# A change to a kernel

A Trainium2 kernel in raw Bass. Each change is traced through the code before it is run; then its result is given, and at the end why.

## The inputs

From the reference program:

~~~python
D_MODEL = 2048
BATCH = 1
SEQ = 256
DEPTH = 1
PLE_DIM = 256
MIX_WIDTH = D_MODEL
HG_KEY = 128
HG_VAL = 128
HG_WIDTH = MIX_WIDTH // 2
HG_HEADS = HG_WIDTH // HG_KEY
ATT_HEAD_DIM = 128
ATT_WIDTH = MIX_WIDTH - HG_WIDTH
ATT_HEADS = ATT_WIDTH // ATT_HEAD_DIM
DILATED_BRANCHES = ((128, 1), (512, 4), (2048, 16))
ATT_BLOCK = 128
CHUNK = 64
D_FF = 5632
CONV_WIDTH = 3
EPS = 1e-6
IN_SIZES = (HG_WIDTH, HG_WIDTH, HG_WIDTH, HG_WIDTH, ATT_WIDTH, ATT_WIDTH, ATT_WIDTH)
IN_COLS = sum(IN_SIZES)
Q_BLOCK = 128
MIX_WIDTH_2 = D_MODEL
DIFF_HEADS = 4
DIFF_QK_DIM = 128
DIFF_V_DIM = 2 * DIFF_QK_DIM
DIFF_WIDTH = DIFF_HEADS * DIFF_V_DIM
GMLP_CHUNK = 128
GMLP_GROUPS = 8
GMLP_GROUP_DIM = 128
GMLP_WIDTH = GMLP_GROUPS * GMLP_GROUP_DIM
IN_DIM = 3 * DIFF_HEADS * 2 * DIFF_QK_DIM // 2 * 2 // 2 * 1 + 0
IN_DIM = 2 * (DIFF_HEADS * 2 * DIFF_QK_DIM) + DIFF_WIDTH + 2 * GMLP_WIDTH
NUM_BUCKETS = 32
MAX_DISTANCE = 128
FFN_HIDDEN = ((8 * D_MODEL // 3 + 255) // 256) * 256
def setup_inputs(seed=0):
    out = dict(first_inputs(seed))
    for name, value in second_inputs(seed + 1).items():
        if name != "x":
            out[name + "_2"] = value
    return out
def setup_inputs(seed=0):
    import zlib
    import numpy as np
    out = dict(_drawn_inputs(seed))
    spreads = {}
    factors = {'conv_b': 2.922,
     'ffn_norm_g_2': 2.906,
     'lambda_q1_2': 5.532,
     'lambda_k2_2': 64.0,
     'subln_g_2': 3.622,
     'gmlp_ln_g_2': 5.632,
     'gmlp_ln_b_2': 23.254,
     'gmlp_b_2': 4.703}
    for name, (base, spread) in spreads.items():
        noise = np.random.default_rng([zlib.crc32(name.encode()), seed]).standard_normal(out[name].shape)
        drawn = base * np.exp(spread * noise) if base else spread * noise
        out[name] = __import__('jax').numpy.asarray(drawn.astype(out[name].dtype))
    for name, factor in factors.items():
        out[name] = (out[name] * factor).astype(out[name].dtype)
    return out
~~~

## The kernel

This version passes the check below. Parts that the changes do not touch are left out, as marked.

~~~python
import itertools
from contextlib import ExitStack
import concourse.bass as bass
import numpy as np
from concourse import mybir
ALU = mybir.AluOpType
ACT = mybir.ActivationFunctionType
AX = mybir.AxisListType
F32 = mybir.dt.float32
F32R = mybir.dt.float32r
U32 = mybir.dt.uint32
P = 128
S = 256
D = 2048
KT = D // P
# ... lines 16 to 18 left out
HH = 8
# ... lines 20 to 22 left out
OUT_ORDER = (2, 3, 0, 1)
IN1_ORDER = (1, 0, 4, 5, 6, 2, 3)
# ... lines 25 to 34 stand in the diff
H_AFTER = {"out1": "up", "down1": "pg1", "pg1": "in2", "out2": "glu", "down2": "pg2", "pg2": "out"}
# ... lines 36 to 42 stand in the diff
LOG_SPLIT = 2.0 ** -63
LAM_INIT = 0.8 - 0.6 * float(np.exp(-0.3 * 0))
PHASES = [("in1", 7, 8, 4), ("out1", 2, 8, 4), ("pe1", 1, 2, 1), ("up", 11, 8, 4), ("down1", 1, 22, 11),
          ("down1b", 1, 22, 11), ("pe2", 1, 2, 1), ("pg1", 2, 8, 4), ("in2", 5, 8, 4), ("out2", 2, 8, 4),
          ("glu", 11, 8, 4), ("down2", 1, 22, 11), ("down2b", 1, 22, 11), ("pg2", 2, 8, 4)]
OUT_PIECES = [(0, 0, 1024), (0, 1024, 1024), (1, 0, 512), (1, 512, 512), (1, 1024, 512)]
FIRST_HALVES = 5
RAW = 4
# ... lines 51 to 55 left out
def bucket_runs():
    half, exact = BUCKETS // 2, BUCKETS // 4
# ... lines 58 to 65 left out
def stream_plan():
    plan, chunk, group, used = {}, 0, 0, [0] * RAW
    last = [None] * RAW
    for name, iters, body, per in PHASES:
# ... lines 70 to 75 left out
                    back[min(i, 1)][j] = min(back[min(i, 1)][j], c - last[j % RAW])
                last[j % RAW] = c
# ... lines 78 to 84 stand in the diff
    plan = stream_plan()
    ctx = ExitStack()
    with ctx:
# ... lines 88 to 90 left out
        def sem(name):
            if name not in sems:
                sems[name] = ctx.enter_context(nc.semaphore(name))
            return sems[name]
# ... lines 95 to 107 left out
        scale = sb("scale", [P, S])
# ... lines 109 to 119 left out
        tok = sb("tok", [P, 90])
        lb = sb("lb", [P, 4 * HH])
        ps = ctx.enter_context(nc.psum_tensor("ps", [P, 8, 512], F32))
# ... lines 123 to 125 left out
        turned_dram = nc.dram_tensor("turned_rows", (P, 1024), F32, kind="Internal").ap()
        bias_dram = nc.dram_tensor("bias_rows", (4, 512), F32, kind="Internal").ap()
        skewed_dram = nc.dram_tensor("skewed_bias_rows", (4, P, S + P), F32, kind="Internal").ap()
        col = {}
        at = 0
        for rows in ROW_TILES:
# ... lines 132 to 136 left out
        def gw(a, n):
            return g_work[:, a:a + n]
# ... lines 139 to 142 left out
        def tiles(ap):
            return ap.rearrange("p (k t) -> p k t", t=S)
        def over_tokens(c, n):
            return c.rearrange("p (k o) -> p k o", o=1).broadcast_to([P, n, S])
        def over_tiles(row, n):
            return row.rearrange("p (o t) -> p o t", o=1).broadcast_to([P, n, S])
# ... lines 149 to 177 left out
        h_turned = {"in2": xw(4096, 1024), "glu": gw(14336, 1024), "pg2": xw(6144, 1024)}
        h_staged = {"in2": xw(5120, 1024), "glu": gw(15360, 1024), "pg2": xw(7168, 1024)}
# ... lines 180 to 185 stand in the diff
        pe_rows = {ph: [back[:, 1024 * n:1024 * (n + 1)] for n in range(4)] for ph, back in pe_back.items()}
        def row_tile(r):
            return gw(5888, P) if r == 0 else rows_in[:, r - 1, :]
        def row_quad(rows, q):
            return rows[:, :, 512 * q:512 * (q + 1)]
        def halves_of(ap):
            return ap.rearrange("p (a c) -> p a c", a=2)
        def block_columns(turned, a):
            return turned.rearrange("p (j a k r) -> p a k j r", j=4, a=2, r=32)[:, a]
        def staged_half(blocks, a):
            return blocks.rearrange("p (i a k r) -> p a k i r", i=4, a=2, r=32)[:, a]
# ... lines 197 to 202 left out
        def in_blocks(ap):
            return ap.rearrange("p k (i r) -> p k i r", r=32)
# ... lines 205 to 218 left out
        factor_u = [xw(4608 + 1024 * n, 1024) for n in range(2)]
# ... lines 220 to 225 left out
        d0 = xw(0, 1024).rearrange("p (n k) -> p n k", n=8)
        d1 = xw(1024, 2048).rearrange("p (n k) -> p n k", n=8)
        def row_source(name):
            src = t["conv_w"][0, int(name[-1])] if name[:-1] == "conv_w" else \
# ... lines 230 to 239 left out
        def iterations(eng, ph, body, peel=0, unroll=False, tail=0):
# ... lines 241 to 253 left out
        def positions(by_chunk):
            return {j: steps({c // 8: f for c, f in by_chunk.items() if c % 8 == j}) for j in range(8)}
# ... lines 256 to 258 left out
        def _(sp):
# ... lines 260 to 271 left out
            def columns(ph, mats, width, kts=KT, at=None, order=None, peel=0, column=None, after=None):
                def body(i):
                    for j in range(plan[ph]["body"]):
                        if at and j in at:
                            at[j](i)
                        if ph == "in1" and isinstance(i, int) and i == 0 and j < RAW:
                            continue
                        gr, q = divmod(j, kts // 4)
                        w = mats[gr]
                        if order:
                            q = order[q]
                        load(ph, i, j, weight(w[0], 4 * q, 4, (column(i) if column else i * width) + w[1], 512), peel > 0)
                    if after:
                        after(i)
                iterations(sp, ph, body, peel=peel, unroll=order is not None)
# ... lines 287 to 318 left out
            def block_column(dram, j):
                return bass.AP(dram.tensor, dram.offset + 256 * j, [[1024, 32], [32 * 1024, 4], [1, 256]])
            def block_rows(ap, j):
                return ap[32 * j:32 * (j + 1), :].rearrange("p (i m) -> p i m", i=4)
            def put_queries(n):
                def put(i):
                    if i == 3 + n // 2:
                        sp.wait_ge(sem("blocks_turned"), n + 1)
                        if n:
                            sp.wait_ge(sem("blocks_loaded"), 64 * n)
                        sp.dma_start(up_turned_dram, query_turned).then_inc(sem("blocks_stored"), 16)
                return put
            def take_queries(n):
                def take(i):
                    if i == 3 + n // 2:
                        sp.wait_ge(sem("blocks_stored"), 16 * (n + 1))
                        if n >= 2:
                            sp.wait_ge(sem("queries_ordered"), n - 1)
                        for j in range(4):
                            sp.dma_start(block_rows(query_blocks[n], j), block_column(up_turned_dram, j)).then_inc(sem("blocks_loaded"), 16)
                return take
            def both(f, g):
                return lambda i: (f(i), g(i))
# ... lines 342 to 352 left out
                    sp.wait_ge(sem("chunks_multiplied"), plan["pg2"]["chunk"])
# ... lines 354 to 372 left out
                sp.wait_ge(sem("chunks_multiplied"), plan["down1"]["chunk"])
# ... lines 374 to 378 left out
                sp.wait_ge(sem("blocks_turned"), n + BEFORE_GLU)
                sp.dma_start(turned_dram, block_turned).then_inc(sem("blocks_stored"), 16)
            def take_blocks(n):
                sp.wait_ge(sem("blocks_stored"), n * 16 + 16 * BEFORE_GLU)
                for j in range(4):
                    sp.dma_start(block_rows(staged, j), block_column(turned_dram, j)).then_inc(sem("blocks_loaded"), 16)
            def put_up_blocks(i, gr):
                sp.wait_ge(sem("blocks_turned"), i * 2 + (gr + 1 + IN1_TURNS))
                sp.dma_start(up_turned_dram, up_block_turned).then_inc(sem("blocks_stored"), 16)
            def take_up_blocks(i, gr):
                sp.wait_ge(sem("blocks_stored"), i * 32 + (16 * gr + 16 + 16 * IN1_TURNS))
                for j in range(4):
                    sp.dma_start(block_rows(up_staged, j), block_column(up_turned_dram, j)).then_inc(sem("blocks_loaded"), 16)
# ... lines 392 to 407 left out
                sp.wait_ge(sem("blocks_turned"), n + 1)
                sp.wait_ge(sem("blocks_loaded"), 64 * n)
                sp.dma_start(up_turned_dram, h_turned[ph]).then_inc(sem("blocks_stored"), 16)
            def take_h_blocks(ph, q):
                sp.wait_ge(sem("blocks_stored"), 16 * (h_block_no(ph, q) + 1))
                if q:
                    sp.wait_ge(sem("factor_ready"), FACTOR[ph] + q)
                for j in range(4):
                    sp.dma_start(block_rows(h_staged[ph], j), block_column(up_turned_dram, j)).then_inc(sem("blocks_loaded"), 16)
# ... lines 417 to 434 left out
            columns("pg1", [(t["w_pg"][0], 0), (t["w_pg"][0], 512)], 1024,
                    peel=1,
# ... lines 437 to 450 left out
            def put_ws(i):
# ... lines 452 to 454 left out
            def take_ws(i):
                if i == 1:
# ... lines 457 to 463 stand in the diff
                        5: at_step(1, lambda: put_h_blocks("glu", 1)), 6: at_step(1, lambda: take_h_blocks("glu", 1))})
            columns("glu", [(t["ffn_w1_2"][0], 0), (t["ffn_w3_2"][0], 0)], 512, peel=2,
                    at={6: earlier(put_blocks), 7: earlier(take_blocks)})
            w = t["ffn_w2_2"][0]
            columns("down2", [(w, 0), (w, 512)], 1024, kts=FT,
# ... lines 469 to 480 left out
        def bank(n, k=1):
            return ps[:, n:n + k, :].rearrange("p b c -> p (b c)")
# ... lines 483 to 499 left out
        def _(pool):
# ... lines 501 to 517 left out
            for l in range(7):
                m = 64 >> l
                for a in range(2):
                    half = level_mask[:, l, a, :].rearrange("p (b m) -> p b m", m=m)
# ... lines 522 to 560 left out
        def _(act):
# ... lines 562 to 570 left out
                    act.wait_ge(sem("chunks_multiplied"), c - SPLIT + 1)
# ... lines 572 to 577 left out
                    act.wait_ge(sem("chunks_multiplied"), c - SPLIT + 1)
# ... lines 579 to 592 left out
                act.wait_ge(sem("half_multiplied"), half)
                A(o[:, 0:512], bank(2 * gr), ACT.Square, accum_out=sum_at(name, 0, n)).then_inc(sem("mixed_squared"), 1)
                act.wait_ge(sem("chunks_multiplied"), chunks)
# ... lines 596 to 614 left out
                act.wait_ge(sem("blocks_loaded"), 64 * (h_block_no(ph, q) + 1))
# ... lines 616 to 691 left out
                act.wait_ge(sem("banks_read"), 2)
                A(z[:, 2048:4096], z[:, 2048:4096], ACT.Sigmoid).then_inc(sem("f_sigmoid"), 1)
            def query_silu():
                act.wait_ge(sem("banks_read"), 4)
# ... lines 696 to 704 left out
                act.wait_ge(sem("chunks_multiplied"), 8 * IN1_ROWS + 4 * no + 4)
                for a in range(2):
                    last = A(gw(dst + 1024 * a + 512 * gr, 512), bank(2 * gr + a), f, scale=tok[:, 4 + a:5 + a])
                last.then_inc(sem("rows_read"), 1)
# ... lines 709 to 712 left out
                act.wait_ge(sem("blocks_loaded"), 64 * (n + 1))
                for a in range(2):
                    last = A(in_blocks(tiles(gw(8192 + 1024 * n, 1024))[:, :, a * P:(a + 1) * P]), staged_half(query_blocks[n], a), ACT.Copy)
                last.then_inc(sem("queries_ordered"), 1)
            def query_evacuation(no):
                act.wait_ge(sem("chunks_multiplied"), 8 * IN1_ROWS + 4 * no + 4)
                if no:
                    act.wait_ge(sem("blocks_turned"), no)
                for a in range(2):
                    last = A(query_rows[:, a, :], bank(2 * (no % 2) + a), ACT.Copy, scale=tok[:, 4 + a:5 + a])
                last.then_inc(sem("rows_read"), 1)
# ... lines 724 to 787 left out
            def done(ph, i, j):
                return chunk_no(ph, i, j) + 1
# ... lines 790 to 797 left out
                    act.wait_ge(sem("chunks_multiplied"), chunk_no(ph, 0, n // 2) + 1)
# ... lines 799 to 804 left out
                7: steps({0: lambda: mixed_square("out1", 1, 1, done("out1", 0, 7), HALVES["out1"] + 2)})})
# ... lines 806 to 823 left out
                act.wait_ge(sem("chunks_multiplied"), done("up", i, 4 * gr + 3))
# ... lines 825 to 828 left out
                    act.wait_ge(sem("blocks_turned"), i * 2 + (gr + IN1_TURNS))
# ... lines 830 to 833 left out
                act.wait_ge(sem("blocks_loaded"), i * 128 + (64 * gr + 64 + 64 * IN1_TURNS))
# ... lines 835 to 839 left out
            def affine(ph, gr):
                def f(i):
# ... lines 842 to 844 left out
                    for n in range(4):
                        c = i * 4 + (44 * gr + n)
                        A(ff_out[gr][:, n, :], ff_sum[gr][:, n, :], ACT.Identity,
                          bias=cols[:, bass.ds(c + col["conv_b"], 1)],
                          scale=cols[:, bass.ds(c + col["conv_w2"], 1)]).then_inc(sem(f"{ph}_tap{gr}"), 1)
# ... lines 850 to 854 left out
                act.wait_ge(sem("chunks_multiplied"), done("glu", i, 3))
# ... lines 856 to 862 left out
                act.wait_ge(sem("blocks_loaded"), i * 64 + 64 * (BEFORE_GLU + 1))
# ... lines 864 to 880 left out
            stream("up", {0: lambda i: (first(lambda: token_roots("up"))(i), earlier(affine("up", 0))(i), earlier(product_high_stored, 2)(i)),
                          2: earlier(second_values), 3: lambda i: (up_evacuation(i, 0), earlier(gelu_gate)(i)),
                          7: lambda i: (up_columns(i, 0), up_evacuation(i, 1))},
                   peel=2, started=True)
# ... lines 885 to 910 left out
            def sigmoid(ph, n):
                act.wait_ge(sem("chunks_multiplied"), done(ph, n // 2, 4 * (n % 2) + 3))
# ... lines 913 to 915 left out
            stream("pg1", unroll=True, started=True, late=True, at={
                0: steps({1: lambda: (row_squares("in2", 1), staged_high("in2", 0))}),
                3: lambda i: sigmoid("pg1", 2 * i),
                4: lambda i: (row_squares("in2", 2 * i), steps({1: lambda: staged_high("in2", 1)})(i)),
                5: steps({1: lambda: turned_high("in2", 2)}),
# ... lines 921 to 928 stand in the diff
                last.then_inc(sem("rows_read"), 1)
            def diff_values(gr):
                act.wait_ge(sem("chunks_multiplied"), done("in2", 3, 4 * gr + 3))
                for a in range(2):
                    last = A(gw(4096 + 1024 * a + 512 * gr, 512), bank(2 * gr + a), ACT.Copy,
                             scale=tok[:, NORMS["in2"] + 12 + a:NORMS["in2"] + 13 + a])
                last.then_inc(sem("rows_read"), 1)
            def gate_variance():
                act.wait_ge(sem("vg_mean"), 1)
                for a in range(2):
                    A(gw(6144 + 1024 * a, 1024), gw(8192 + 1024 * a, 1024), ACT.Square, bias=stat[:, 60 + a:61 + a],
                      accum_out=tok[:, a:a + 1]).then_inc(sem("vg_squared"), 1)
                act.wait_ge(sem("vg_squared"), 2)
                A(tok[:, 2:4], tok[:, 0:2], ACT.Sqrt, bias=eps[:, 0:1], scale=1.0 / 1024).then_inc(sem("vg_rooted"), 1)
            def map_exponentials(n, rows):
                act.wait_ge(sem("diff_max"), n)
                for k in range(8):
# ... lines 946 to 952 stand in the diff
                high_part(g, 2 + gr, tiles(factor_u[gr]))
            def map_copies():
                act.wait_ge(sem("diff_transposed"), 1)
                A(xw(3072, 1536), bank(4, 3), ACT.Copy).then_inc(sem("diff_probs_copied"), 1)
            def diff_squares():
# ... lines 958 to 962 left out
                A(stat[:, 48:56], stat[:, 48:56], ACT.Sqrt, bias=eps[:, 0:1], scale=1.0 / 256).then_inc(sem("diff_rooted"), 1)
            def diff_high(q):
                act.wait_ge(sem("diff_turned"), q + 1)
                for k in range(4):
                    last = A(g[:, 4 * q + k, 0:S], bank(4 + 2 * q, 2)[:, k * S:(k + 1) * S], ACT.Copy,
                             scale=c_of("subln_g_2", k % 2, 1))
                last.then_inc(sem("factor_high"), 1)
# ... lines 970 to 981 stand in the diff
                37: lambda: diff_high(0),
                38: lambda: diff_high(1),
                39: lambda: factor_high(0)}))
            stream("out2", unroll=True, at={
                0: steps({0: lambda: (factor_gelu(1), factor_high(1)), 1: lambda: row_squares("glu", 1)}),
                3: steps({1: lambda: staged_high("glu", 1)}),
                4: lambda i: row_squares("glu", 2 * i),
                5: steps({1: lambda: turned_high("glu", 2)}),
                7: steps({0: lambda: staged_high("glu", 0)})})
# ... lines 991 to 999 left out
            def last_turned_high():
                act.wait_ge(sem("factor_ready"), FACTOR["pg2"] + 3)
# ... lines 1002 to 1006 left out
                7: steps({0: lambda: sigmoid("pg2", 1)})})
            act.wait_ge(sem("h_ready"), H_READY["out"] + 2)
            def last_sigmoid(a):
                A(sigmoids["pg2"][1][:, 512 * a:512 * (a + 1)], bank(2 + a), ACT.Sigmoid).then_inc(sem("last_sigmoid"), 1)
# ... lines 1011 to 1019 left out
            act.wait_ge(sem("half_multiplied"), HALVES["pg2"] + 4)
# ... lines 1021 to 1024 left out
            act.wait_ge(sem("chunks_multiplied"), done("pg2", 1, 7))
# ... lines 1026 to 1033 left out
        def _(pe):
# ... lines 1035 to 1049 left out
                pe.wait_ge(sem("scale_diagonal"), SPREAD[ph])
# ... lines 1051 to 1057 left out
                pe.wait_ge(sem("banks_read"), plan[ph]["group"])
# ... lines 1059 to 1082 left out
            def rows_done(ph, n):
                if ph == "in2":
                    pe.wait_ge(sem("sigmoid_done"), n)
            def group_free(ph, i, gr):
                first_groups = plan[ph]["group"]
                if ph == "in1":
# ... lines 1089 to 1091 left out
                    elif n >= 2 * IN1_ROWS + 2:
                        pe.wait_ge(sem("rows_read"), n - 2 * IN1_ROWS - 1)
                    elif n:
                        pe.wait_ge(sem("banks_read"), n - 1)
                elif ph == "out1":
                    if i == 0:
                        pe.wait_ge(sem("rows_read"), 9 + gr)
# ... lines 1099 to 1104 left out
                elif ph == "down1":
                    pe.wait_ge(sem("up_rows"), plan["up"]["iters"] * 2 + (gr - 1))
# ... lines 1107 to 1113 left out
                elif ph == "down2b":
                    pe.wait_ge(sem("h_ready"), H_READY["pg2"] + gr + 1)
                elif ph in ("pg1", "pg2") and i:
                    pe.wait_ge(sem("sigmoid_done"), 4 * (ph == "pg2") + gr + 1)
                elif ph == "pg1":
                    pe.wait_ge(sem("pe_read"), 7 + gr)
                elif ph == "pg2":
                    pe.wait_ge(sem("h_ready"), H_READY["pg2"] + 3 + gr)
                elif ph == "out2" and i:
# ... lines 1123 to 1136 stand in the diff
                    lo = w_lo[j % SPLIT][:, :].rearrange("p (k n) -> p k n", k=4)
                    for k in range(k0, k0 + n):
# ... lines 1139 to 1144 left out
                part_of(j0 + 1, 0, 2, 2).then_inc(sem("half_multiplied"), 1)
                part_of(j0, 1, 0, 4).then_inc(sem("chunks_multiplied"), 1)
                part_of(j0 + 1, 1, 0, 4).then_inc(sem("chunks_multiplied"), 1)
            def stream(ph, x, ready=None, order=None, at=None, middle=None, tail=0, peel=0, unroll=False, inside=None):
# ... lines 1149 to 1151 left out
                def body(i):
                    for j in range(pl["body"]):
# ... lines 1154 to 1167 left out
                        hi = w_hi[j % SPLIT][:, :].rearrange("p (k n) -> p k n", k=4)
# ... lines 1169 to 1175 stand in the diff
                            for k in range(4):
# ... lines 1177 to 1186 left out
                            last.then_inc(sem("chunks_multiplied"), 1)
# ... lines 1188 to 1192 left out
                        for n in range(4):
                            if n == 2 and middle and j in middle:
                                middle[j](i)
                            if begun and inside and (j, n) in inside:
# ... lines 1197 to 1206 stand in the diff
                                continue
                            if rows and n % 2 == 0:
# ... lines 1209 to 1211 left out
                                    last.then_inc(sem("half_multiplied"), 1)
# ... lines 1213 to 1217 left out
                        last.then_inc(sem("chunks_multiplied"), 1)
                iterations(pe, ph, body, peel=1 if ph in SPREAD else peel, tail=tail, unroll=unroll or ph == "in2")
            def embedding(ph, after, turned):
                no = int(ph[-1])
                pe.wait_ge(sem("p_ready"), no)
                for j in range(2):
# ... lines 1224 to 1239 left out
                    last.then_inc(sem("chunks_multiplied"), 1)
# ... lines 1241 to 1298 left out
            def last_queries(keys, zq, zk, b, n0, done):
                for n in range(4):
                    last = mm(bank(b, 2)[:, n * S:(n + 1) * S], in_order(zq, n0 + n, 1), keys(zk, n0 + n, 2), start=True, stop=True)
                last.then_inc(sem(done), 1)
            def first_queries(keys, zq, zk, b, done):
                for n in range(HH):
                    last = mm(bank(b, 2)[:, n * P:(n + 1) * P], in_order(zq, n, 0), keys(zk, n, 0), start=True, stop=True)
                last.then_inc(sem(done), 1)
            def attention_scores(n):
                if n < 2:
                    pe.wait_ge(sem("blocks_loaded"), 64 * (3 + n))
                if n == 0:
                    pe.wait_ge(sem("queries_ordered"), 2)
# ... lines 1312 to 1318 left out
            def turn_probabilities(n):
# ... lines 1320 to 1328 left out
                for k in range(8):
                    src = p0[:, k, :] if n == 2 else p1[:, k, n * P:(n + 1) * P]
# ... lines 1331 to 1334 left out
                pe.wait_ge(sem("rows_read"), 6)
# ... lines 1336 to 1342 left out
            def recurrent_rows():
                pe.wait_ge(sem("factor_ready"), FACTOR["out1"] + 2)
                pe.wait_ge(sem("level_merged"), 8)
                pe.wait_ge(sem("rows_read"), 8)
# ... lines 1347 to 1375 left out
            stream("out1", g, ("factor_ready", FACTOR["out1"]), order=(4, 5, 0, 1), unroll=True,
                   middle={0: steps({0: lambda: turn_recurrent(0)})},
                   at={1: steps({0: lambda: turn_recurrent(1)}), 4: steps({0: lambda: transpose_p("out1", 1)})})
            embedding("pe1", 3, "up")
            stream("up", xa, ("factor_ready", FACTOR["up"]), peel=1,
                   inside={(0, 2): lambda: turn("up", 2), (1, 0): lambda: turn("up", 3)})
            stream("down1", g, ("up_low", 0), unroll=True, at={9: lambda i: transpose_p("down1", 2)})
            stream("down1b", g, ("up_low", 0), unroll=True)
            embedding("pe2", 7, "pg1")
# ... lines 1385 to 1398 stand in the diff
                    hd = n % 4
                    src = d0[:, 2 * hd, :] if n < 4 else d1[:, 2 * hd, (n // 4 - 1) * P:(n // 4) * P]
                    last = nc.tensor.transpose(bank(4, 3)[:, n * P:(n + 1) * P], src, ident[:, :])
                last.then_inc(sem("diff_transposed"), 1)
            def spatial():
# ... lines 1404 to 1409 left out
                                  start=True, stop=True)
# ... lines 1411 to 1417 stand in the diff
                    mm(o0, ptd[:, hd, :], in2_tok[:, 0, hd, :], start=True, stop=True)
# ... lines 1419 to 1421 left out
            def turn_diff():
                pe.wait_ge(sem("diff_normed"), 1)
                for q in range(2):
                    for k in range(4):
                        for a in range(2):
                            last = nc.tensor.transpose(bank(4 + 2 * q, 2)[:, k * S + a * P:k * S + (a + 1) * P],
# ... lines 1428 to 1439 stand in the diff
            stream("down2", g, ("glu_low", 0), unroll=True)
            stream("down2b", g, ("glu_low", 0), unroll=True)
            stream("pg2", xa, ("factor_ready", FACTOR["pg2"]), unroll=True, inside={(1, 2): lambda: turn("pg2", 3)})
        @block.vector
        def _(dve):
# ... lines 1445 to 1474 left out
            def scale_diagonal(at, second=None):
# ... lines 1476 to 1478 left out
                last.then_inc(sem("scale_diagonal"), 1)
            def copy_scale(ph):
                dve.wait_ge(sem("scale_spread"), SPREAD[ph])
                V.tensor_copy(scale[:, :], bank(7)[:, 0:S]).then_inc(sem("scale_ready"), 1)
                dve.wait_ge(sem("scale_ready"), SPREAD[ph])
# ... lines 1484 to 1507 left out
            def turned_low(ph, q):
                gain, x = FACTORS[ph]
                src = tiles(bank(turn_bank(q), 2))
# ... lines 1511 to 1517 left out
                dve.wait_ge(sem("blocks_stored"), 16 * n)
                for a in range(2):
                    last = V.transpose(block_columns(h_turned[ph], a), row_quad(h_rows, q)[:, a, :].rearrange("p (k j c) -> p k j c", k=4, c=32))
                last.then_inc(sem("blocks_turned"), 1)
# ... lines 1522 to 1565 left out
                            dve.wait_ge(sem("chunks_multiplied"), chunk_no(ph, i, j) + 1)
# ... lines 1567 to 1575 left out
                            dve.wait_ge(sem("chunks_multiplied"), chunk_no(ph, i, j) + 1)
                            evac(i, j // per)
                iterations(dve, ph, body, peel=peel, unroll=last or unroll, tail=tail)
            def sum_halves(gr, dst):
                return V.tensor_reduce(dst, halves(gr).rearrange("p b (a t) -> p b t a", a=2), AX.X, ALU.add)
            def slab(ap, i, gr):
                if isinstance(i, int):
                    return tiles(ap[:, (2 * i + gr) * 1024:(2 * i + gr + 1) * 1024])
                return tiles(ap[:, bass.ds(i * 2048 + gr * 1024, 1024)])
# ... lines 1585 to 1648 left out
            def lower_bounds():
                dve.wait_ge(sem("lb_exp"), 1)
                then(V.reciprocal(lb[:, 16:24], lb[:, 8:16]))
                then(V.tensor_tensor(lb[:, 8:16], lb[:, 8:16], lb[:, 16:24], ALU.mult))
# ... lines 1653 to 1667 stand in the diff
                    dve.wait_ge(sem("blocks_stored"), 16 * no)
                for a in range(2):
                    last = V.transpose(block_columns(query_turned, a), query_rows[:, a, :].rearrange("p (k j c) -> p k j c", k=4, c=32))
                last.then_inc(sem("blocks_turned"), 1)
            def evac_first(i, gr, late=False):
                if i in (2, 3):
                    turn_queries(2 * i + gr - 4)
                if i < IN1_ROWS and ((i, gr) != (1, 1) or late):
                    dst = slab(z, IN1_ORDER[i], gr)
                    if i < 2:
                        sum_halves(gr, dst).then_inc(sem("groups_summed"), 1)
                        dve.wait_ge(sem("groups_summed"), 2 * i + gr + 1)
                    src = dst if i < 2 else tiles(bank(2 * gr, 2))
                    V.tensor_tensor(dst, src, over_tiles(scale[:, :], 4), ALU.mult).then_inc(sem("banks_read"), 1)
            def late_queries():
                dve.wait_ge(sem("chunks_multiplied"), 16)
# ... lines 1684 to 1813 left out
                dve.wait_ge(sem("rows_read"), 9 + q)
# ... lines 1815 to 1900 left out
                    dve.wait_ge(sem("blocks_stored"), i * 32 + (16 * gr + 16 * IN1_TURNS))
                for a in range(2):
                    last = V.transpose(block_columns(up_block_turned, a), up_rows[:, a, :].rearrange("p (k j c) -> p k j c", k=4, c=32))
                last.then_inc(sem("blocks_turned"), 1)
# ... lines 1905 to 1936 left out
            def gate(ph, n):
                dve.wait_ge(sem("sigmoid_done"), 4 * (ph == "pg2") + n + 1)
                s = sigmoids[ph][n % 2]
                if n == 0:
                    dve.wait_ge(sem("pe_loaded"), 32 if ph == "pg2" else 16)
# ... lines 1942 to 1944 left out
            stream("pg1", lambda i, gr: gate("pg1", 2 * i + gr), unroll=True, started=True,
                   at={0: steps({1: lambda: turn_h("in2", 1)}), 1: steps({1: lambda: staged_low("in2", 0)}),
                       4: steps({0: lambda: turn_h("in2", 0), 1: lambda: staged_low("in2", 1)}), 5: steps({1: lambda: turned_low("in2", 2)})})
            dve.wait_ge(sem("lam_exp"), 1)
# ... lines 1949 to 1955 stand in the diff
                dve.wait_ge(sem("vg_rooted"), 1)
                then(V.reciprocal(tok[:, 4:6], tok[:, 2:4]))
# ... lines 1958 to 1963 left out
            def gate_gain():
# ... lines 1965 to 1967 left out
            def gate_shift():
# ... lines 1969 to 1978 left out
            def masked_maps(n, rows, b, w):
                dve.wait_ge(sem("diff_scores"), n + 1)
                dve.wait_ge(sem("bias_masked"), 1)
                src = bank(b, w // 64).rearrange("p (h m k) -> p h m k", m=2, k=w)
                for m in range(2):
                    last = V.scalar_tensor_tensor(rows.rearrange("p (h m) k -> p h m k", m=2)[:, :, m, :], src[:, :, m, :],
                                                  ATT_SCALE, bias[:, :, S - w:S], ALU.mult, ALU.add)
                last.then_inc(sem("diff_masked"), 1)
            def map_maxima(n, rows, c):
                dve.wait_ge(sem("diff_masked"), n)
                V.tensor_reduce(stat[:, c:c + 8], rows, AX.X, ALU.max, negate=True).then_inc(sem("diff_max"), 1)
            def map_sums(n, rows, c):
                dve.wait_ge(sem("diff_exp"), 8 * n)
                then(V.tensor_reduce(stat[:, c:c + 8], rows, AX.X, ALU.add))
            def map_inverses():
                then(V.reciprocal(stat[:, 32:48], stat[:, 16:32]))
                r = stat[:, 32:48].rearrange("p (a m) -> p a m", m=2)[:, :, 1]
                then(V.tensor_scalar(r, r, lam[:, 5:6], None, ALU.mult))
            def normalized(rows, c, w):
                inverse_sums = stat[:, c:c + 8].rearrange("p (n o) -> p n o", o=1).broadcast_to([P, 8, w])
                then(V.tensor_tensor(rows, rows, inverse_sums, ALU.mult))
            def difference(rows):
                v = rows.rearrange("p (h m) k -> p h m k", m=2)
                return V.tensor_tensor(v[:, :, 0, :], v[:, :, 0, :], v[:, :, 1, :], ALU.add)
# ... lines 2003 to 2030 left out
            def factor_low(gr):
                dve.wait_ge(sem("mixed2_ready"), gr + 1)
                low_part(g, 2 + gr, tiles(factor_u[gr]))
            stream("in2", evac_second, unroll=True, at=positions({
                0: lambda: (turned_low("in2", 3), row_sums("in2")),
                1: lambda: row_scale("in2"),
# ... lines 2037 to 2051 stand in the diff
                37: lambda: diff_low(0),
                38: lambda: diff_low(1),
# ... lines 2054 to 2058 left out
                   at={0: steps({0: lambda: (factor_product(1), factor_low(1)), 1: lambda: staged_low("glu", 0)}),
                       3: steps({0: lambda: turn_h("glu", 0)}), 4: steps({1: lambda: staged_low("glu", 1)}),
                       5: steps({1: lambda: turned_low("glu", 2)}), 7: steps({0: lambda: turn_h("glu", 1)})})
            def glu_product(i, gr):
# ... lines 2063 to 2065 left out
                dve.wait_ge(sem("blocks_turned"), i + BEFORE_GLU)
# ... lines 2067 to 2073 left out
                dve.wait_ge(sem("blocks_stored"), i * 16 + 16 * BEFORE_GLU)
                for a in range(2):
                    last = V.transpose(block_columns(block_turned, a), glu_rows[:, a, :].rearrange("p (k j c) -> p k j c", k=4, c=32))
                last.then_inc(sem("blocks_turned"), 1)
# ... lines 2078 to 2134 left out
~~~

## The check

Each version is built for the chip and then run in the instruction-level simulator with its race detector on. The run must end, and the outputs must be finite and agree with the reference within bounds. A version can fail by a data race, a semaphore race, a deadlock, NaN or inf, wrong values, a read of memory that it has not written, or a refusal by the build. The simulator fills memory that was never written with NaN and refuses most reads of bytes that still belong to an earlier tile.

## Change 1, to the kernel above

~~~diff
--- before.py
+++ after.py
@@ -25,10 +25,11 @@
 IN1_ROWS = 2
 IN1_TURNS = 4
 UP_TURNS = 22
-BEFORE_GLU = IN1_TURNS + UP_TURNS + 4
+BEFORE_MAPS = IN1_TURNS + UP_TURNS + 2
+BEFORE_GLU = IN1_TURNS + UP_TURNS + 8
 COLUMN_PHASES = ("in2",)
 NORMS = {"out1": 6, "down1": 20, "up": 34, "in2": 48, "glu": 62, "out": 76}
-HALVES = {"out1": 10, "down1": 36, "down1b": 38, "pg1": 40, "out2": 48, "down2": 74, "down2b": 76, "pg2": 78}
+HALVES = {"out1": 10, "down1": 36, "down1b": 38, "pg1": 40, "out2": 52, "down2": 78, "down2b": 80, "pg2": 82}
 NORM_NO = {"out1": 1, "up": 2, "down1": 3, "in2": 4, "glu": 5, "out": 6}
 ROWS_SQUARED = {"up": 0, "in2": 4, "glu": 8, "out": 12}
 H_READY = {"up": 0, "pg1": 4, "in2": 8, "glu": 12, "pg2": 16, "out": 20}
@@ -36,7 +37,7 @@
 GAIN_ROW_NO = {"out1": 1, "down1": 2, "out": 3}
 TURNED = {"in1": 0, "up": 4, "pg1": 8, "in2": 10, "glu": 12, "pg2": 13}
 H_BLOCKS = {"in2": 2, "glu": 2, "pg2": 3}
-H_BLOCKS_BEFORE = {"in2": 0, "glu": 2, "pg2": 15}
+H_BLOCKS_BEFORE = {"in2": 0, "glu": 6, "pg2": 19}
 SPREAD = {"in1": 1, "in2": 2}
 IN2_ORDER = (0, 1, 4, 2, 3)
 BUCKETS, MAX_DIST = 32, 128
@@ -78,7 +79,7 @@
         plan[name] = dict(iters=iters, body=body, per=per, chunk=chunk, group=group,
                           used=list(used), uses=uses, back=back)
         chunk += iters * body
-        group += 2 * IN1_ROWS if name == "in1" else 6 if name == "in2" else iters * 2 if name in COLUMN_PHASES else 0
+        group += 2 * IN1_ROWS if name == "in1" else 2 if name == "in2" else iters * 2 if name in COLUMN_PHASES else 0
         used = [u + iters * n for u, n in zip(used, uses)]
     return plan
 def two_blocks_program(nc: bass.Bass, t: dict, out: bass.AP):
@@ -180,6 +181,8 @@
         query_blocks = [gw(10240 + 1024 * (n % 2), 1024) for n in range(4)]
         h_parts = [x_in[:, 1024 * n:1024 * (n + 1)] for n in range(3)]
         up_rows, up_block_turned, up_staged = h_parts[0].rearrange("p (a c) -> p a c", a=2), h_parts[1], h_parts[2]
+        map_rows, map_turned = gw(8192, 1024).rearrange("p (a c) -> p a c", a=2), gw(9216, 1024)
+        map_blocks = [gw(4096, 1024), gw(5120, 1024), gw(2048, 1024), gw(3072, 1024)]
         sigmoids = {"pg1": [ffw(0, 1024), ffw(1024, 1024)], "pg2": [gw(8192, 1024), gw(9216, 1024)]}
         pe_out = {"pe1": gw(8192, 4096), "pe2": gw(10240, 4096)}
         pe_back = {"pe1": xw(0, 4096), "pe2": ffw(0, 4096)}
@@ -457,7 +460,24 @@
                     sp.wait_ge(sem("bias_stored"), 48)
                     for j in range(4):
                         sp.dma_start(block_rows(ws_staged, j), block_column(up_turned_dram, j)).then_inc(sem("bias_landed"), 16)
-            columns("in2", [(t["w_in_2"][0], 0), (t["w_in_2"][0], 512)], 1024, peel=5, at={2: put_ws, 3: take_ws},
+            def put_maps(half):
+                def put(i):
+                    if i in (1, 2):
+                        n = 2 * (i - 1) + half
+                        sp.wait_ge(sem("blocks_turned"), BEFORE_MAPS + n + 1)
+                        sp.wait_ge(sem("blocks_loaded"), 64 * (BEFORE_MAPS + n))
+                        sp.dma_start(turned_dram, map_turned).then_inc(sem("blocks_stored"), 16)
+                return put
+            def take_maps(half):
+                def take(i):
+                    if i in (1, 2):
+                        n = 2 * (i - 1) + half
+                        sp.wait_ge(sem("blocks_stored"), 16 * (BEFORE_MAPS + n + 1))
+                        for j in range(4):
+                            sp.dma_start(block_rows(map_blocks[n], j), block_column(turned_dram, j)).then_inc(sem("blocks_loaded"), 16)
+                return take
+            columns("in2", [(t["w_in_2"][0], 0), (t["w_in_2"][0], 512)], 1024, peel=5,
+                    at={1: put_maps(0), 2: both(take_maps(0), put_ws), 3: take_ws, 5: put_maps(1), 6: take_maps(1)},
                     column=lambda i: 1024 * IN2_ORDER[i])
             columns("out2", [(t["w_out_2"][0], 0), (t["w_out_2"][0], 512)], 1024, peel=2,
                     at={1: at_step(1, lambda: put_h_blocks("glu", 0)), 2: at_step(1, lambda: take_h_blocks("glu", 0)),
@@ -921,8 +941,22 @@
                 7: steps({0: lambda: sigmoid("pg1", 1)})})
             sigmoid("pg1", 3)
             high("pg1", 1, 9)
+            def map_evacuation(n):
+                act.wait_ge(sem("chunks_multiplied"), done("in2", n // 2, 4 * (n % 2) + 3))
+                act.wait_ge(sem("scale_diagonal"), SPREAD["in2"])
+                if n:
+                    act.wait_ge(sem("blocks_turned"), BEFORE_MAPS + n)
+                for a in range(2):
+                    last = A(map_rows[:, a, :], bank(2 * (n % 2) + a), ACT.Copy, scale=tok[:, NORMS["in2"] + 12 + a:NORMS["in2"] + 13 + a])
+                last.then_inc(sem("rows_read"), 1)
+            def order_maps(n):
+                act.wait_ge(sem("blocks_loaded"), 64 * (BEFORE_MAPS + n + 1))
+                for a in range(2):
+                    last = A(in_blocks(tiles(gw(1024 * n, 1024))[:, :, a * P:(a + 1) * P]), staged_half(map_blocks[n], a), ACT.Copy)
+                last.then_inc(sem("queries_ordered"), 1)
             def gate_gelu(gr):
                 act.wait_ge(sem("chunks_multiplied"), done("in2", 2, 4 * gr + 3))
+                act.wait_ge(sem("blocks_stored"), 16 * (BEFORE_MAPS + 4))
                 for a in range(2):
                     last = A(gw(8192 + 1024 * a + 512 * gr, 512), bank(2 * gr + a), ACT.Gelu_apprx_tanh,
                              scale=tok[:, NORMS["in2"] + 12 + a:NORMS["in2"] + 13 + a], accum_out=stat[:, 56 + 2 * a + gr:57 + 2 * a + gr])
@@ -946,7 +980,7 @@
                     c = k + (8 if n == 1 else 0)
                     A(rows[:, k, :], rows[:, k, :], ACT.Exp, bias=stat[:, c:c + 1]).then_inc(sem("diff_exp"), 1)
             def factor_gelu(gr):
-                act.wait_ge(sem("banks_read"), plan["in2"]["group"] + 5 + gr)
+                act.wait_ge(sem("banks_read"), plan["in2"]["group"] + 1 + gr)
                 A(factor_u[gr], factor_u[gr], ACT.Gelu_apprx_tanh).then_inc(sem("u_gelu"), 1)
             def factor_high(gr):
                 act.wait_ge(sem("mixed2_ready"), gr + 1)
@@ -970,12 +1004,19 @@
             stream("in2", unroll=True, at=positions({
                 0: lambda: (turned_high("in2", 3), row_squares("in2", 3)),
                 1: lambda: token_roots("in2"),
+                3: lambda: map_evacuation(0),
+                7: lambda: map_evacuation(1),
+                8: lambda: order_maps(0),
+                11: lambda: map_evacuation(2),
+                12: lambda: order_maps(1),
+                15: lambda: map_evacuation(3),
                 19: lambda: gate_gelu(0),
-                20: lambda: map_exponentials(1, d1),
-                22: lambda: map_exponentials(2, d0),
-                23: lambda: gate_gelu(1),
-                25: gate_variance,
-                27: lambda: (map_copies(), diff_values(0)),
+                21: lambda: map_exponentials(1, d1),
+                23: lambda: map_exponentials(2, d0),
+                24: lambda: gate_gelu(1),
+                26: gate_variance,
+                27: lambda: diff_values(0),
+                28: map_copies,
                 31: lambda: diff_values(1),
                 33: diff_squares,
                 36: lambda: factor_gelu(0),
@@ -1123,14 +1164,10 @@
                     pe.wait_ge(sem("h_ready"), H_READY["glu"] + gr + 1)
                 elif ph == "out2":
                     pe.wait_ge(sem("banks_read"), first_groups + gr - 1)
-                elif ph == "in2" and i == 2:
-                    pe.wait_ge(sem("banks_read"), first_groups + 3)
-                elif ph == "in2" and i > 2:
-                    pe.wait_ge(sem("rows_read"), 2 * i + gr + 5)
-                elif gr == 0 and isinstance(i, int) and i == 0:
-                    rows_done(ph, 3)
-                else:
-                    pe.wait_ge(sem("banks_read"), first_groups + i * 2 + (gr - 1))
+                elif ph == "in2" and i == 0:
+                    rows_done(ph, 3 + gr)
+                elif ph == "in2":
+                    pe.wait_ge(sem("rows_read"), 2 * i + gr + 9)
             def last_chunks(x, gr, i, j0):
                 def part_of(j, a, k0, n):
                     hi = w_hi[j % SPLIT][:, :].rearrange("p (k n) -> p k n", k=4)
@@ -1169,7 +1206,7 @@
                         lo = w_lo[j % SPLIT][:, :].rearrange("p (k n) -> p k n", k=4)
                         x0 = 4 * (order[q] if order else q)
                         begun = isinstance(i, int) and i == 0
-                        rows = ph == "in1" and i >= IN1_ROWS or ph == "in2" and i in (2, 3) or \
+                        rows = ph == "in1" and i >= IN1_ROWS or ph == "in2" and i < 4 or \
                             ph not in ("in1",) + COLUMN_PHASES
                         narrow = ph == "in1" and i >= 2 or ph == "in2" and i == 4
                         if opening:
@@ -1197,10 +1234,6 @@
                                 inside[j, n]()
                             if begun and ph in SPREAD and (j, n) == (3, 2):
                                 spread_scale(ph)
-                            if begun and ph in COLUMN_PHASES and (j, n) == (0, 2):
-                                rows_done(ph, 4)
-                            if begun and ph in COLUMN_PHASES and (j, n) == (4, 3):
-                                pe.wait_ge(sem("scale_ready"), SPREAD[ph])
                             if rows and q < per - 1:
                                 for a in range(2):
                                     last = by_rows(2 * gr, x[:, x0 + n, :], hi[:, n, :], lo[:, n, :], q == 0 and n == 0, False, a)
@@ -1385,14 +1418,15 @@
             stream("pg1", g, ("factor_ready", FACTOR["pg1"]), unroll=True,
                    inside={(0, 2): lambda: turn("pg1", 2), (1, 0): lambda: turn("pg1", 3)},
                    at={6: steps({1: lambda: turn("in2", 2)})})
-            G = plan["in2"]["group"]
-            def late_maps():
-                pe.wait_ge(sem("banks_read"), G + 4)
-                for n in range(2):
-                    last_queries(in_order, 0, 2048, 4 + 2 * n, 4 * n, "diff_scores")
+            def late_maps(n):
+                if n == 0:
+                    pe.wait_ge(sem("scale_ready"), SPREAD["in2"])
+                pe.wait_ge(sem("queries_ordered"), 3 + n)
+                pe.wait_ge(sem("blocks_loaded"), 64 * (BEFORE_MAPS + 3 + n))
+                last_queries(in_runs, 0, 2048, 4 + 2 * n, 4 * n, "diff_scores")
             def early_maps():
                 pe.wait_ge(sem("diff_masked"), 1)
-                first_queries(in_order, 0, 2048, 4, "diff_scores")
+                first_queries(in_runs, 0, 2048, 4, "diff_scores")
             def transpose_maps():
                 pe.wait_ge(sem("diff_probs"), 1)
                 for n in range(12):
@@ -1411,7 +1445,7 @@
                 last.then_inc(sem("spatial_done"), 1)
             def diff_attend():
                 pe.wait_ge(sem("spatial_copied"), 1)
-                pe.wait_ge(sem("rows_read"), 14)
+                pe.wait_ge(sem("rows_read"), 18)
                 ptd = xw(3072, 1536).rearrange("p (n q) -> p n q", q=P)
                 for hd in range(4):
                     o0, o1 = bank(4, 2)[:, hd * S:(hd + 1) * S], bank(6, 2)[:, hd * S:(hd + 1) * S]
@@ -1428,12 +1462,13 @@
                                                        diff_rows[:, 1024 * a + (4 * q + k) * P:1024 * a + (4 * q + k + 1) * P], ident[:, :])
                     last.then_inc(sem("diff_turned"), 1)
             stream("in2", g_high, ("factor_ready", FACTOR["in2"]), inside={(1, 2): lambda: turn("in2", 3)}, at=positions({
-                18: late_maps,
-                21: early_maps,
-                27: transpose_maps,
-                30: spatial,
+                18: lambda: late_maps(0),
+                22: early_maps,
+                28: transpose_maps,
                 33: diff_attend,
-                37: turn_diff}))
+                37: turn_diff}), middle=positions({
+                19: lambda: late_maps(1),
+                30: spatial}))
             stream("out2", g, ("factor_ready", FACTOR["out2"]), unroll=True,
                    at={6: steps({1: lambda: turn("glu", 2)})})
             stream("glu", xa, ("factor_ready", FACTOR["glu"]), inside={(1, 2): lambda: turn("glu", 3)}, peel=1)
@@ -1653,15 +1688,17 @@
                 then(V.tensor_tensor(lb[:, 0:8], lb[:, 8:16], lb[:, 8:16], ALU.subtract))
                 then(V.tensor_scalar(lb[:, 24:32], lb[:, 0:8], -1.0, 1.0, ALU.mult, ALU.add))
             def evac_second(i, gr):
-                if i in (2, 3):
-                    return
-                dst = tiles(factor_u[gr]) if i == 4 else slab(gw(0, 4096), i, gr)
-                src = tiles(bank(2 * gr, 2))
                 if i < 2:
-                    sum_halves(gr, dst).then_inc(sem("groups_summed"), 1)
-                    dve.wait_ge(sem("groups_summed"), 2 * i + gr + 5)
-                    src = dst
-                V.tensor_tensor(dst, src, over_tiles(scale[:, :], 4), ALU.mult).then_inc(sem("banks_read"), 1)
+                    turn_maps(2 * i + gr)
+                if i == 4:
+                    V.tensor_tensor(tiles(factor_u[gr]), tiles(bank(2 * gr, 2)), over_tiles(scale[:, :], 4), ALU.mult)\
+                        .then_inc(sem("banks_read"), 1)
+            def turn_maps(n):
+                dve.wait_ge(sem("rows_read"), 11 + n)
+                dve.wait_ge(sem("blocks_stored"), 16 * (BEFORE_MAPS + n))
+                for a in range(2):
+                    last = V.transpose(block_columns(map_turned, a), map_rows[:, a, :].rearrange("p (k j c) -> p k j c", k=4, c=32))
+                last.then_inc(sem("blocks_turned"), 1)
             def turn_queries(no):
                 dve.wait_ge(sem("rows_read"), no + 1)
                 if no:
@@ -1949,7 +1986,7 @@
             then(V.tensor_tensor(lam[:, 4:5], lam[:, 3:4], lam[:, 2:3], ALU.subtract))
             then(V.tensor_scalar(lam[:, 5:6], lam[:, 4:5], -LAM_INIT, None, ALU.add))
             def gate_mean():
-                dve.wait_ge(sem("rows_read"), 12)
+                dve.wait_ge(sem("rows_read"), 16)
                 then(V.tensor_reduce(stat[:, 60:62], stat[:, 56:60].rearrange("p (a n) -> p a n", a=2), AX.X, ALU.add))
                 V.tensor_scalar(stat[:, 60:62], stat[:, 60:62], -1.0 / 1024, None, ALU.mult).then_inc(sem("vg_mean"), 1)
             def standardize():
@@ -2037,15 +2074,15 @@
                 2: lambda: copy_scale("in2"),
                 4: turn_ws,
                 5: subln_scaled,
-                18: lambda: masked_maps(1, d1, 4, S),
-                19: lambda: map_maxima(1, d1, 8),
-                21: lambda: (masked_maps(2, d0, 4, P), map_maxima(2, d0, 0)),
-                22: lambda: map_sums(1, d1, 24),
-                23: lambda: (map_sums(2, d0, 16), map_inverses(), normalized(d1, 40, S)),
-                24: lambda: (gate_mean(), normalized(d0, 32, P), difference(d0), difference(d1).then_inc(sem("diff_probs"), 1)),
-                25: standardize,
-                26: gate_gain,
-                27: gate_shift,
+                19: lambda: masked_maps(1, d1, 4, S),
+                20: lambda: map_maxima(1, d1, 8),
+                22: lambda: (masked_maps(2, d0, 4, P), map_maxima(2, d0, 0)),
+                23: lambda: map_sums(1, d1, 24),
+                24: lambda: (map_sums(2, d0, 16), map_inverses(), normalized(d1, 40, S)),
+                25: lambda: (gate_mean(), normalized(d0, 32, P), difference(d0), difference(d1).then_inc(sem("diff_probs"), 1)),
+                26: standardize,
+                27: gate_gain,
+                28: gate_shift,
                 30: add_bias,
                 34: normed_diff,
                 36: lambda: factor_product(0),
~~~

### Trace

1. Hunks in order.
 - Constants: `BEFORE_MAPS` = 28, `BEFORE_GLU` = 34, `HALVES` from out2 on +4, `H_BLOCKS_BEFORE` glu 6 and pg2 19.
 - `stream_plan`: in2 adds 2 to `group`, not 6.
 - Buffers: `map_rows` gw 8192–9215, `map_turned` gw 9216–10239, `map_blocks` at gw 4096, 5120, 2048, 3072.
 - SP: `put_maps`/`take_maps` through `turned_dram`, with `blocks_stored` and `blocks_loaded`.
 - ACT: `map_evacuation`, `order_maps`, a new wait in `gate_gelu`, a renumbered `factor_gelu`, shifted positions.
 - PE: `group_free` for in2, `rows` for i < 4, two removed waits, `late_maps(n)`, `in_runs` keys, `late_maps(1)` and `spatial` in `middle`, `rows_read` 18.
 - DVE: `evac_second`, `turn_maps`, `gate_mean` at 16, later positions.

2. Turn counts. Earlier turns are 4 + 22 + 2 in2 h-blocks = 28, which is `BEFORE_MAPS`. Four maps give 32 and two glu h-blocks give 34 = `BEFORE_GLU`. glu's h-block base becomes 26 + 6 = 32. For pg2, 6 + 2 + 11 = 19. These agree.

3. Halves. pg1 starts at 40 and has four groups, giving 44. in2 now has eight row groups, giving 52. out2 adds 4 and glu adds 22, giving 78 for down2, then 80 and 82. These agree.

4. `rows_read`. The old wait 2i+gr+5 at i=3 was 11 for the first gate result, so 10 precede in2. Map evacuations make 11–14, gates 15–16, values 17–18. The PE wait `2 * i + gr + 9` gives 11,12 at i=1; 13,14 at i=2; 15,16 at i=3; 17,18 at i=4. Each is the previous reader of the same bank pair. `gate_mean` at 16, `diff_attend` at 18 and `turn_maps` at 11+n fit.

5. `banks_read`. Only i=4 increments now, twice. `factor_gelu` waits for group + 1 + gr. out2's `first_groups + gr - 1` becomes group + 1 and group + 2. No in2 wait on `groups_summed` remains.

6. First groups of in2. pg1's rows 2 and 3 sat in banks 0,1 and 2,3. `rows_done(ph, 3 + gr)` waits for `sigmoid_done` 3, then 4. Row matmuls touch only `2*gr` and its neighbour, so the removed wait at (0,2) is replaced by the one at gr=1. The removed `scale_ready` wait is now in `late_maps(0)`, the next printed user of banks 4–7 after `spread_scale` wrote bank 7.

7. Scale for rows. `map_evacuation(0)` reads tok columns 60,61 and waits for `scale_diagonal` at 2, issued by DVE from `row_scale`. The body of `row_scale` is left out; the diagonal is made from the token scale, so its completion should follow those columns.

8. One trip by hand, n=0. Chunk 3 done, ACT copies banks 0,1 to `map_rows`, `rows_read` 11. DVE waits for 11 and `blocks_stored` 448, transposes, `blocks_turned` 29. SP at (1,1) waits for 29 and `blocks_loaded` 1792, stores, 464. At (1,2) it waits for 464 and issues four loads, 1856. ACT's `order_maps(0)` waits for 64*29 = 1856. The Trainium skill, in "DMA: Bandwidth & Descriptors", says only the full count proves that data landed and that in-flight DMAs sharing a semaphore can fill each other's count. Could that occur here? Each store waits for all earlier loads, and each load waits for its store, so every threshold has one meaning.

9. Reuse at n=1..3. `map_evacuation(n)` waits for `blocks_turned` 28+n, freeing `map_rows`. `turn_maps(n)` waits for `blocks_stored` 16*(28+n), freeing `map_turned`. `turned_dram` is rewritten only after `blocks_loaded` 64*(28+n). `gate_gelu` overwrites gw 8192–10239 after 16*32, which covers the last store and, through it, the last transpose.

10. Can SP stall? RAW is 4. At (2,5), map 3's store follows load 20, whose raw slot held chunk 16. ACT is by then past that conversion. The store needs `turn_maps(3)` at chunk 15, which needs map 2's store at chunk 17, whose preceding load 16 needs raw chunk 12. `order_maps(1)` at 12 needs the load at 14, preceded by load 13 and raw chunk 9. No cycle.

11. `late_maps(1)` stands in the middle of chunk 19 while DVE's `masked_maps(1, ...)` is at position 19 and waits for two `diff_scores`. Would DVE withhold chunk 19's low weights? The hook order is left out. However, the unchanged `2: copy_scale` waits for `spread_scale`, which PE issues inside chunk 3, and `turned_low("in2", 3)` at 0 needs PE's (1,2). So hook j follows conversion j+1. Chunk 19 is therefore available. `late_maps(1)` needs map 3's load at SP (2,6), after load 21, raw chunk 17, already converted. The same ordering covers `spatial` in chunk 30 against `add_bias` at 30.

12. Which bytes do the scores read? `order_maps` fills gw 0–1023 and 1024–2047, queries 0–3 and 4–7. Keys stay in gw 2048–4095, in block order, read by `in_runs`. `late_maps(0)` waits for `queries_ordered` 3 (2 from in1 plus one) and `blocks_loaded` 64*31, map 2. `late_maps(1)` takes 4 and 64*32. `early_maps` follows both. The body of `in_runs` is left out; the key layout `(i a k r)` is what `staged_half` undoes.

13. Values. `diff_values` writes gw 4096–6143 at 27 and 31. Those bytes were `map_blocks[0]` and `[1]`, read only by `order_maps` earlier on ACT. Intervening semaphore chains through PE (`late_maps`, `diff_masked`, exponentials) separate them.

14. PSUM. Scores use banks 4–7, running groups use 0–3. `early_maps` rewrites banks 4,5 after `diff_masked` 1. Transposes at 28 wait for `diff_probs` from DVE 25, and `map_copies` at 28 follows. `diff_values(0)` at 27 needs chunk 27, which PE finishes first. DVE 20/ACT 21, PE 22/DVE 22/ACT 23, DVE 25/ACT 26/DVE 26 form no backward wait.

15. Python forms. in2 has five iterations with peel 5 on SP and unrolling elsewhere, so `i in (1, 2)` and `i < 4` see integers. New ACT copies are fp32 512-wide bank reads and [P,4,4,32] views on both sides, both legal.

16. Earlier tenants of the early-written bytes, gw 8192–10239 at chunk 3 and gw 4096–6143 at about 10. pe1's output sat at gw 8192 and was put away before pg1. Where `ws_staged` and its turned copy lie is left out, so this stays open without evidence of a clash.

17. Weighing. No count, cycle or reuse breaks on the printed lines. The riskiest new access is `gate_gelu` writing over `map_rows` and `map_turned`, closed by `act.wait_ge(sem("blocks_stored"), 16 * (BEFORE_MAPS + 4))`. Residual risk is the unseen placement of the ws buffers and `in_runs`. The forecast is a pass.

Verdict before the run: it passes the check (chance of passing: 81 in 100).

### Result

The version passed the check. It also gave the right result on a Trainium2 chip.

## Why change 1 passed

A near version failed with a data race:

~~~text
PsumBankConflict: PSUM bank conflict (core 0): Activation READ(ps) and the earlier PE WRITE(ps) both use PSUM bank 2, partitions 0-31, and nothing orders them: the earlier instruction is PE instruction #10986 and engine Activation is only synchronized with PE instructions through #10975.
Prior Instruction I-11209 :  PE Matmult out=[dt.float32@ps_set+1024:[[4096, 128], [1, 512]]] in=[dt.float32r@w_lo0_set+1536:[[2048, 128], [1, 512]], dt.float32r@xa_set+5632:[[8192, 128], [1, 128]]] start_tensor_calc=False stop_tensor_calc=False tile_size=(128, 128) tile_position=(0, 0) 
[cut]
~~~

From that version to this one:

~~~diff
--- before.py
+++ after.py
@@ -30,5 +30,5 @@
 COLUMN_PHASES = ("in2",)
 NORMS = {"out1": 6, "down1": 20, "up": 34, "in2": 48, "glu": 62, "out": 76}
-HALVES = {"out1": 10, "down1": 36, "down1b": 38, "pg1": 40, "out2": 48, "down2": 74, "down2b": 76, "pg2": 78}
+HALVES = {"out1": 10, "down1": 36, "down1b": 38, "pg1": 40, "out2": 52, "down2": 78, "down2b": 80, "pg2": 82}
 NORM_NO = {"out1": 1, "up": 2, "down1": 3, "in2": 4, "glu": 5, "out": 6}
 ROWS_SQUARED = {"up": 0, "in2": 4, "glu": 8, "out": 12}
~~~

The easiest place to break is the base table for `half_multiplied`. `in2` now has `ph == "in2" and i < 4`, so eight row groups raise the semaphore once each, where `i in (2, 3)` gave four. From 40, `pg1` adds 4 and `in2` adds 8, so `out2` starts at 52. Then 4 and 22 give 78 for `down2`, and 2 and 2 give 80 and 82. The changed `HALVES` line says exactly this.

The near version differs only in that line and keeps `out2` at 48 and `pg2` at 78. Every later wait there is met four increments early. `act.wait_ge(sem("half_multiplied"), HALVES["pg2"] + 4)` asks for 82, the count already reached when `pg2` starts; its own fourth half is number 86.

The message fits: Activation reads PSUM bank 2 while a PE matmul from `xa` writes it with nothing ordering the two. `pg2` streams `xa` and its second group uses banks 2 and 3, so this wait is the likely one, though the message does not name it.

The deciding rule comes from the code: a wait on a cumulative semaphore must count every earlier increment. The PSUM skill page and the message both treat unordered use of one bank and quadrant by two engines as an error.

The trace in hindsight. The forecast was right. Step 3 decided it: it recounted 44, 52, 78, 80 and 82 from the eight row groups, and the near version's race shows what the old bases cost. Step 7 leaned on the left-out body of `row_scale`, step 11 on inferred hook order, step 12 on the unseen `in_runs`, and step 16 left the ws buffers open. The pass, with a correct chip result, settles the doubts of steps 12 and 16 for this version. Step 17 named the reuse under `gate_gelu` as riskiest; no run tests removing its `blocks_stored` wait (not run).

To carry over. When a change makes more groups of a phase raise a cumulative semaphore, recount the base of every later phase that waits on it: a base left too low passes early and lets a reader into a PSUM bank that PE is still writing.
